# A change to a kernel

A Trainium2 kernel in Tile. Each change is traced through the code before it is run; then its result is given, and at the end why.

## The inputs

From the reference program:

~~~python
D_MODEL = 1024
BATCH = 1
SEQ = 256
DEPTH = 1
GRID_W = 64
CTX_LEN = 256
ATTN_WIDTH = 512
N_HEADS = 8
N_KV_HEADS = 2
HEAD_DIM = ATTN_WIDTH // N_HEADS
KV_REP = N_HEADS // N_KV_HEADS
KV_WIDTH = N_KV_HEADS * HEAD_DIM
CONV_WIDTH = D_MODEL - ATTN_WIDTH
CONV_HEADS = 8
CONV_K = 3
MIX_WIDTH = ATTN_WIDTH + CONV_WIDTH
IN_COLS = ATTN_WIDTH + 2 * KV_WIDTH + 3 * CONV_WIDTH
ROPE_THETA = 10000.0
ROPE_AXIS_DIM = HEAD_DIM // 2
ROPE_FREQS = ROPE_AXIS_DIM // 2
Q_BLOCK = 128
N_GROUPS = 4
EXPERTS_PER_GROUP = 8
N_EXPERTS = N_GROUPS * EXPERTS_PER_GROUP
TOP_K = 2
D_EXPERT = 768
MOE_BLOCK = 128
N_MOD = 6
EPS = 1e-6
N_META = 16
CHUNK = 128
PAD = CHUNK - N_META
RET_HEADS = 4
RET_DK = D_MODEL // RET_HEADS
RET_DV = 2 * RET_DK
SB_HEADS = D_MODEL // 64
SB_DH = 64
D_FF = -(-8 * D_MODEL // (3 * 256)) * 256
ROPE_BASE = 10000.0
NORM_EPS = 1e-6
GN_EPS = 1e-5
PROJ_WIDTH = sum(PROJ_SPLIT)
_drawn_inputs = setup_inputs
def setup_inputs(seed=0):
    out = dict(first_inputs(seed))
    for name, value in second_inputs(seed + 1).items():
        if name != "x":
            out[name + "_2"] = value
    return out
def setup_inputs(seed=0):
    import zlib
    import numpy as np
    out = dict(_drawn_inputs(seed))
    spreads = {}
    factors = {'norm1_g': 3.33,
     'q_norm_g': 8.0,
     'k_norm_g': 6.264,
     'attn_out_g': 4.248,
     'conv_out_g': 7.474,
     'norm2_g': 3.214,
     'norm_mix_post_2': 3.342,
     'norm_ffn_pre_2': 3.456,
     'norm_ffn_post_2': 4.617}
    for name, (base, spread) in spreads.items():
        noise = np.random.default_rng([zlib.crc32(name.encode()), seed]).standard_normal(out[name].shape)
        drawn = base * np.exp(spread * noise) if base else spread * noise
        out[name] = __import__('jax').numpy.asarray(drawn.astype(out[name].dtype))
    for name, factor in factors.items():
        out[name] = (out[name] * factor).astype(out[name].dtype)
    return out
~~~

## The kernel

This version passes the check below. Parts that the changes do not touch are left out, as marked.

~~~python
import math
from contextlib import ExitStack
import numpy as np
import concourse.bass as bass
import concourse.tile as tile
from concourse import mybir
from concourse._compat import with_exitstack
F32 = mybir.dt.float32
F32R = mybir.dt.float32r
BF = mybir.dt.bfloat16
AF = mybir.ActivationFunctionType
ALU = mybir.AluOpType
AX = mybir.AxisListType
PSUM = bass.MemoryType.PSUM
D = 1024
NE = 32
DE = 768
CAP = 32
EPS = 1e-6
GN_EPS = 1e-5
PIECE = 1536
FK = 2
FD = 0
YB = 1
HLB = 3
KP = 2
@with_exitstack
def block_pair_kernel(ctx: ExitStack, tc: tile.TileContext, A, out, dbg=None, stop=None):
    nc = tc.nc
    V, S, T, SP = nc.vector, nc.scalar, nc.tensor, nc.sync
    dbg = dbg or {}
    def dump(name, ap):
        if name in dbg:
            SP.dma_start(dbg[name], ap)
    const = ctx.enter_context(tc.tile_pool(name="const", bufs=1))
    mid_stack = ctx.enter_context(ExitStack())
    raw = ctx.enter_context(tc.tile_pool(name="raw", bufs=3))
    hlp = [None]
    cnt = [0]
    def nm(s):
        cnt[0] += 1
        return f"{s}_{cnt[0]}"
    def load_raw(src, n):
        t = raw.tile([128, 6144], F32, tag="raw", name=nm("raw"))
        SP.dma_start(t[:, :n], src)
        return t[:, :n]
    def split_w(ap, shape):
        n = int(np.prod(shape))
        h = hlp[0].tile([128, PIECE], F32R, tag="wh", name=nm("wh"))
        l = hlp[0].tile([128, PIECE], F32R, tag="wl", name=nm("wl"))
        pat = {1: "p (a) -> p a", 2: "p (a b) -> p a b"}[len(shape)]
        kw = {"a": shape[0]} if len(shape) == 2 else {}
        hv = h[:, :n].rearrange(pat, **kw) if len(shape) == 2 else h[:, :n]
        lv = l[:, :n].rearrange(pat, **kw) if len(shape) == 2 else l[:, :n]
        S.activation(hv, ap, AF.Copy)
        V.tensor_sub(lv, ap, hv)
        return hv, lv
    def const_load(name, shape, src=None, eng=None, pool=None):
        t = (pool or const).tile(shape, F32, tag=name, name=name, bufs=1)
        (eng or SP).dma_start(t, src if src is not None else A[name])
        return t
    def bcast_row(ap, n):
        return bass.AP(tensor=ap.tensor, offset=ap.offset, ap=[[0, 128], [1, n]])
    def rms_scale(pool, ss, m, n, P=128, eps=EPS):
        bf = 1 if m > 64 else 2
        v = pool.tile([P, m], F32, tag=f"rms_v{m}", name=nm("rv"), bufs=bf)
        r = pool.tile([P, m], F32, tag=f"rms_r{m}", name=nm("rr"), bufs=bf)
        t = pool.tile([P, m], F32, tag=f"rms_t{m}", name=nm("rt"), bufs=bf)
# ... lines 69 to 80 left out
    x_sb = const.tile([128, 2, D], F32, tag="x_sb", name="x_sb")
    mod_order = [0, 1, 2, 3]
    mid = mid_stack.enter_context(tc.tile_pool(name="mid", bufs=1, side="right"))
    AS = mid.tile([128, 2, D], F32, tag="AS", name="AS")
    ss2 = mid.tile([128, 2], F32, tag="ss2", name="ss2")
    A2b, sh2b = AS[:, 0], AS[:, 1]
    with ExitStack() as p1:
        big = p1.enter_context(tc.tile_pool(name="big", bufs=1, side="right"))
        sm = p1.enter_context(tc.tile_pool(name="sm", bufs=2, side="right"))
        hlp[0] = p1.enter_context(tc.tile_pool(name="hl1", bufs=2, side="right"))
        pacc = p1.enter_context(tc.tile_pool(name="pacc", bufs=2, space=PSUM))
        ptr = p1.enter_context(tc.tile_pool(name="ptr", bufs=2, space=PSUM))
        pms = p1.enter_context(tc.tile_pool(name="pms", bufs=2, space=PSUM))
        sc = sm.tile([128, 8, 2], F32, tag="sc", name="sc")
# ... lines 95 to 98 left out
        cst = const.tile([128, 8, 4], F32R, tag="cst", name="cst")
        S.activation(cst[:, :, 0:2], sc, AF.Copy)
        V.tensor_sub(cst[:, :, 2:4], sc, cst[:, :, 0:2])
        def mod_chunk(ci):
            rt = load_raw(A["w_mod"][ci], 4096)
            ps = pacc.tile([128, 512], F32, tag="pacc", name=nm("pm"))
# ... lines 105 to 110 left out
            m5 = sm.tile([5, 512], F32, tag="m5", name=nm("m5"), bufs=1)
# ... lines 112 to 114 left out
        def mod_bcast(ci, dst):
            m5 = mod_chunk(ci)
            pb = pms.tile([128, 512], F32, tag="pms", name=nm("pb"))
            T.matmul(pb, sel5[:, 2:130], m5, start=True, stop=True)
            return pb
        xnT = {}
        def norm_T(src, name, keep=None):
            dst = big.tile([128, 8, 256], F32, tag="T8", name="T" + name, bufs=2)
            for t in range(2):
                if keep is not None:
                    xt = keep[:, t, :]
                else:
                    xt = sm.tile([128, D], F32, tag="tokc", name=nm("tokc"), bufs=1)
                SP.dma_start(xt, src[t * 128:(t + 1) * 128, :])
                xn = sm.tile([128, D], F32, tag="xn", name=nm("xn"), bufs=1)
                ss = sm.tile([128, 1], F32, tag="ss", name=nm("ss"))
# ... lines 131 to 134 left out
                for g in range(2):
                    pt = ptr.tile([128, 4, 128], F32, tag="ptr", name=nm("pt"))
# ... lines 137 to 142 left out
        pcol = pms.tile([128, 16, 2], F32, tag="pcol", name="pcol", bufs=1)
# ... lines 144 to 148 left out
        cols = sm.tile([128, 16, 2], F32, tag="cols", name="cols", bufs=1)
# ... lines 150 to 153 left out
        for i, name in enumerate(("x", "c")):
            h = big.tile([128, 8, 256], F32R, tag="H" + name, name="H" + name)
            l = big.tile([128, 8, 256], F32R, tag="L" + name, name="L" + name)
# ... lines 157 to 166 left out
        qk_ps = [pacc.tile([128, 512], F32, tag="pacc", name=nm("pq")) for _ in range(2)]
        kv_ps = [pms.tile([128, 256], F32, tag="pms", name=nm("pkv")) for _ in range(2)]
        kvc_ps = [ptr.tile([128, 256], F32, tag="ptr", name=nm("pkc")) for _ in range(2)]
# ... lines 170 to 186 left out
        qs = big.tile([128, 2, 512], F32, tag="qs", name="qs")
        ks = big.tile([128, 4, 128], F32, tag="ks", name="ks")
        vs = big.tile([128, 4, 128], F32, tag="vs", name="vs")
        ssq = sm.tile([128, 24], F32, tag="ssq", name="ssq")
# ... lines 191 to 196 left out
        sqt = sm.tile([128, 1024], F32, tag="xn", name="sqt", bufs=1)
        S.activation(sqt, qs.rearrange("p t c -> p (t c)"), AF.Square)
        V.tensor_reduce(ssq[:, 0:16], sqt.rearrange("p (h d) -> p h d", d=64), axis=AX.X, op=ALU.add)
        sqk = sm.tile([128, 512], F32, tag="ropt", name="sqk", bufs=1)
# ... lines 201 to 209 left out
        def rope(xt, t, n):
            tmp = sm.tile([128, 512], F32, tag="ropt", name=nm("ropt"), bufs=1)
# ... lines 212 to 222 left out
        kT = big.tile([128, 512], F32, tag="kT", name="kT")
        qT = big.tile([128, 4, 256], F32, tag="qT", name="qT")
        for t in range(2):
            rope(ks[:, 2 + t], t, 128)
        pt = ptr.tile([128, 4, 128], F32, tag="ptr", name=nm("pt"))
# ... lines 228 to 230 left out
        for t in range(2):
            rope(qs[:, t], t, 512)
            pt = ptr.tile([128, 4, 128], F32, tag="ptr", name=nm("pt"))
# ... lines 234 to 241 left out
        cv = big.tile([128, 4, 256], F32, tag="cv", name="cv")
        pr_c = pms.tile([8, 256], F32, tag="pcol", name="pr_c", bufs=1)
        vpad = sm.tile([128, 258], F32, tag="vpad", name="vpad", bufs=1)
        V.memset(vpad, 0.0)
        for i in range(2):
            rt = load_raw(A["w_in"][1 + i], 6144)
            rv = rt.rearrange("p (k n) -> p k n", k=8)
            for cb in range(2):
                pcs = []
                for w3 in range(3):
                    c0 = w3 * 256 + cb * 128
                    wh, wl = split_w(rv[:, :, c0:c0 + 128], (8, 128))
                    ps = pacc.tile([128, 256], F32, tag="pacc", name=nm("pc"))
# ... lines 255 to 258 left out
                    if w3 < 2:
                        sb = sm.tile([128, 256], F32, tag=f"cv{w3}", name=nm("cvs"), bufs=1)
# ... lines 261 to 267 left out
                y = sm.tile([128, 256], F32, tag="cvq", name=nm("cvy"), bufs=1)
# ... lines 269 to 272 left out
                sq = sm.tile([128, 256], F32, tag="cvq", name=nm("cvq"), bufs=1)
                S.activation(sq, cv[:, ch], AF.Square)
                T.matmul(pr_c, selh[:, ch], sq, start=(ch == 0), stop=(ch == 3))
        mH = big.tile([128, 8, 256], F32R, tag="Hc", name="mH")
        mL = big.tile([128, 8, 256], F32R, tag="Lc", name="mL")
        def head_norm(src, pr, g, b0):
            r = rms_scale(sm, pr, 256, 1, P=8)
            for b in range(4):
                pb = pms.tile([128, 256], F32, tag="pms", name=nm("pb"))
                T.matmul(pb, selhT[:, b], r, start=True, stop=True)
                V.scalar_tensor_tensor(src[:, b], src[:, b], g[:, b:b + 1], pb, op0=ALU.mult, op1=ALU.mult)
            S.activation(mH[:, b0:b0 + 4], src, AF.Copy)
            V.tensor_sub(mL[:, b0:b0 + 4], src, mH[:, b0:b0 + 4])
        head_norm(cv, pr_c, cog, 4)
        aT = big.tile([128, 4, 256], F32, tag="qs", name="aT")
        for g in range(2):
            gp = slice(g * 64, (g + 1) * 64)
            for t in range(2):
                PT = big.tile([128, 4, 4, 128], F32, tag="T8", name=nm("PT"), bufs=2)
                for i in range(4):
                    ps = pacc.tile([128, 512], F32, tag="pacc", name=nm("psc"))
                    T.matmul(ps, qT[gp, i, t * 128:(t + 1) * 128], kT[gp, :], start=True, stop=True)
                    mx = sm.tile([128, 1], F32, tag="mx", name=nm("mx"))
                    V.tensor_reduce(mx, ps, axis=AX.X, op=ALU.max)
                    V.tensor_scalar(mx, mx, -0.125, None, op0=ALU.mult)
                    Pm = sm.tile([128, 512], F32, tag="Pm", name=nm("Pm"))
                    sm_ = sm.tile([128, 1], F32, tag="smx", name=nm("smx"))
# ... lines 300 to 302 left out
                    pt = ptr.tile([128, 4, 128], F32, tag="ptr", name=nm("pt"))
# ... lines 304 to 309 left out
                po = pacc.tile([64, 4, 128], F32, tag="pacc", name=nm("po"))
# ... lines 311 to 314 left out
        pr_a = pms.tile([8, 256], F32, tag="pcol", name="pr_a", bufs=1)
        for b in range(4):
            sq = sm.tile([128, 256], F32, tag="cvq", name=nm("cvq"), bufs=1)
# ... lines 318 to 322 left out
        gt1b = big.tile([128, D], F32, tag="Lx", name="gt1b")
        n2g = sm.tile([128, D], F32, tag="tokc", name="n2g", bufs=1)
# ... lines 325 to 334 left out
        pss = [pacc.tile([128, 512], F32, tag="pacc", name=nm("pw")) for _ in range(2)] + \
              [ptr.tile([128, 512], F32, tag="ptr", name=nm("pw")) for _ in range(2)]
        for half, kb in ((0, 4), (1, 0)):
            rt = load_raw(A["w_out"][1 - half], 4096)
            for k in range(4):
                wh, wl = split_w(rt[:, k * 1024:(k + 1) * 1024], (1024,))
                first, last = (half == 0 and k == 0), (half == 1 and k == 3)
                for t in range(2):
                    tk = slice(t * 128, (t + 1) * 128)
# ... lines 344 to 347 left out
        for t in range(2):
            for n in range(2):
                cs = slice(n * 512, (n + 1) * 512)
                tm = sm.tile([128, 512], F32, tag="ropt", name=nm("tm"), bufs=1)
                V.tensor_mul(tm, pss[2 * t + n], gt1b[:, cs])
                V.tensor_add(x_sb[:, t, cs], x_sb[:, t, cs], tm)
            sq = sm.tile([128, D], F32, tag="xn", name=nm("sq"), bufs=1)
# ... lines 355 to 357 left out
    mo = moe_stack.enter_context(tc.tile_pool(name="mo", bufs=1))
    ps = moe_stack.enter_context(tc.tile_pool(name="ps", bufs=4, space=PSUM))
    def ps2(shape, dt=F32):
        n = int(np.prod(shape[1:]))
        t = ps.tile([128, 1024 * (1 if dt == F32 else 2)], dt, tag="ps", name=nm("ps"))
        v = t[:shape[0], :n]
        if len(shape) == 3:
            v = v.rearrange("p (a b) -> p a b", a=shape[1])
        return v
    xb = [mo.tile([128, 2, D], BF, tag=f"xb{i}", name=f"xb{i}") for i in range(3)]
    Pm = mo.tile([128, 2, NE, 2, CAP], BF, tag="Pm", name="P1h")
    wslot = mo.tile([128, NE // 2], F32, tag="wslot", name="wslot")
    W = mo.tile([128, 2, NE], F32, tag="W", name="W")
    W_over = mo.tile([128, 2, NE], F32, tag="W_over", name="W_over")
    cmax = mo.tile([128, 1], mybir.dt.int32, tag="cmax", name="cmax")
    idb = const.tile([128, 128], BF, tag="idb", name="idb")
    V.tensor_copy(idb, ident)
    with ExitStack() as rs:
        ro = rs.enter_context(tc.tile_pool(name="ro", bufs=1, side="right"))
# ... lines 377 to 380 left out
        tri = ro.tile([128, 128], BF, tag="tri", name="tri")
        trif = const_load("tri_lt", [128, 128], pool=ro)
        V.tensor_copy(tri, trif)
        oneb = ro.tile([128, 128], BF, tag="oneb", name="oneb")
        V.memset(oneb, 1.0)
        onef = ro.tile([128, 1], F32, tag="onef", name="onef")
        V.memset(onef, 1.0)
        hx2 = ro.tile([128, 2, D], F32, tag="hx2", name="hx2")
        res = ro.tile([128, 2, D], F32, tag="res", name="res")
        hx2T = ro.tile([128, 8, 256], F32, tag="hx2T", name="hx2T")
# ... lines 391 to 403 left out
        lgT = ro.tile([36, 256], F32, tag="lgT", name="lgT")
# ... lines 405 to 408 left out
        lg = ro.tile([128, 2, 36], F32, tag="lg", name="lg")
# ... lines 410 to 415 left out
        def small(shape, name, dt=F32):
            return ro.tile([128] + shape, dt, tag=name, name=name)
        def bc(ap, n):
            return ap[:, :, None].to_broadcast([128, 2, n])
        def first_max(vals, n, name, mx):
            V.tensor_reduce(mx, vals, axis=AX.X, op=ALU.max)
            eq = small([2, n], name + "q")
            V.tensor_tensor(eq, vals, bc(mx, n), op=ALU.is_ge)
            V.tensor_tensor(eq, eq, rev[:, None, 8 - n:].to_broadcast([128, 2, n]), op=ALU.mult)
            m2 = small([2], name + "m")
            V.tensor_reduce(m2, eq, axis=AX.X, op=ALU.max)
            oh = small([2, n], name + "o")
            V.tensor_tensor(oh, eq, bc(m2, n), op=ALU.is_equal)
            return oh
# ... lines 430 to 462 left out
        SEL = small([2, NE], "SEL")
# ... lines 464 to 467 left out
        rp = ps2([128, 3, NE])
        T.matmul(rp[:, 0], tri, SELb[:, 0], start=True, stop=True)
        T.matmul(rp[:, 1], oneb, SELb[:, 0], start=True, stop=False)
        T.matmul(rp[:, 1], tri, SELb[:, 1], start=False, stop=True)
        T.matmul(rp[:, 2], oneb, SELb[:, 0], start=True, stop=False)
        T.matmul(rp[:, 2], oneb, SELb[:, 1], start=False, stop=True)
        rank = small([2, NE], "rank")
        V.tensor_copy(rank, rp[:, 0:2])
        cm = small([1], "cm")
        V.tensor_reduce(cm, rp[:, 2], axis=AX.X, op=ALU.max)
        V.tensor_copy(cmax, cm)
        V.scalar_tensor_tensor(W_over, rank, float(CAP), W, op0=ALU.is_ge, op1=ALU.mult)
        rk2 = small([2, NE], "rk2")
        V.scalar_tensor_tensor(rk2, SEL, -4096.0, rank, op0=ALU.mult, op1=ALU.add)
        PW = res.rearrange("p t (e s) -> p t e s", e=NE)
        wp = ps2([128, NE // 2])
        for t in range(2):
            for d in range(2):
                V.tensor_tensor(Pm[:, t, :, d], iom[:, None, :].to_broadcast([128, NE, CAP]),
                                rk2[:, t, :, None].to_broadcast([128, NE, CAP]), op=ALU.is_equal)
            V.tensor_tensor(PW[:, t], Pm[:, t, :, 0], W[:, t, :, None].to_broadcast([128, NE, CAP]), op=ALU.mult)
        for e in range(NE):
            for d in range(2):
                for t in range(2):
                    T.matmul(wp[(e % 2) * 64 + d * 32:(e % 2) * 64 + d * 32 + 32, e // 2:e // 2 + 1],
                             PW[:, t, e], onef, start=(t == 0), stop=(t == 1),
                             tile_position=(0, (e % 2) * 64 + d * 32))
        V.tensor_copy(wslot, wp)
    mid_stack.close()
    dump("W", W)
    mw = moe_stack.enter_context(tc.tile_pool(name="mw", bufs=1, reuse_waits="tile"))
    hlp[0] = moe_stack.enter_context(tc.tile_pool(name="hl2", bufs=HLB, reuse_waits="tile"))
    acc = mw.tile([128, 2, D], F32, tag="acc", name="acc")
    gt2b = mw.tile([128, D], F32, tag="gt2b", name="gt2b")
    NK = 8 - FK
    X4s = [mw.tile([128, max(FK, 1), 2, 64], F32, tag=f"X4{i}", name=f"X4{i}") for i in range(2)]
    for i in range(2):
        V.memset(X4s[i], 0.0)
    def gather(p):
        px = ps2([128, 8, 64])
        for j in range(8):
            for t in range(2):
                for b in range(3):
                    xv = xb[b][:, t].rearrange("p (q j) -> p j q", j=8)
                    T.matmul(px[:, j], xv[:, j], Pm[:, t, 2 * p:2 * p + 2, 0, :],
                             start=(t == 0 and b == 0), stop=(t == 1 and b == 2))
        X = mw.tile([128, NK, 2, 64], F32R, tag="X", name=nm("X"), bufs=2)
        X4 = X4s[p % 2]
        pe = px.rearrange("p j (e s) -> p j e s", e=2)
        S.activation(X[:, :, :, 0:32], pe[:, 0:NK], AF.Copy)
        V.tensor_sub(X[:, :, :, 32:64], pe[:, 0:NK], X[:, :, :, 0:32])
        if FK:
            S.activation(X4[:, :, :, 0:32], pe[:, NK:8], AF.Copy)
        pst = ps2([128, 256], BF)
        for t in range(2):
            T.transpose(pst[:, t * 128:(t + 1) * 128],
                        Pm[:, t, 2 * p:2 * p + 2].rearrange("p e d s -> p (e d s)"), idb)
        ST = mw.tile([128, 256], F32R, tag="ST", name=nm("ST"), bufs=3)
        S.activation(ST, pst, AF.Copy)
        return X, X4, ST
    def expert_in(rt, XX, half, GU, which):
        X, X4, _ = XX
        po = ps2([64, 2, 512])
        rv = rt.rearrange("p (k n) -> p k n", k=8)
        for k in range(FK):
            for n in range(2):
                T.matmul(po[:, n, 0:384], X4[:, k, half, :], rv[:, NK + k, n * 384:(n + 1) * 384],
                         start=(k == 0), stop=False)
        for q in range(NK // KP):
            wh, wl = split_w(rv[:, KP * q:KP * q + KP], (KP, 768))
            for k in range(KP):
                kk = KP * q + k
                for w in (wh, wl):
                    for n in range(2):
                        T.matmul(po[:, n, 0:384], X[:, kk, half, :], w[:, k, n * 384:(n + 1) * 384],
                                 start=(kk == 0 and not FK and w is wh), stop=(kk == NK - 1 and w is wl))
        S.activation(GU[half * 64:half * 64 + 64, which].rearrange("p (n f) -> p n f", n=2), po[:, :, 0:384], AF.Copy)
    last_silu = [None]
    def expert_mid(GU):
        sums = []
        for which in range(2):
            gv = GU[:, which].rearrange("p (f b) -> p b f", b=6)
            pt = ps2([128, 6, 128])
            for b in range(6):
                T.transpose(pt[:, b], gv[:, b], ident)
            sv = mw.tile([128, 12, 32], F32, tag=f"sv{which}", name=nm("sv"), bufs=1 + which)
            V.tensor_reduce(sv, pt.rearrange("p b (e h s) -> p (b e) s h", e=2, h=2), axis=AX.X, op=ALU.add)
            sums.append(sv)
        sg, su = sums
        last_silu[0] = S.activation(sg, sg, AF.Silu)
        V.tensor_mul(su, sg, su)
        st = mw.tile([128, 12, 64], F32R, tag="st", name=nm("st"), bufs=2)
        S.activation(st[:, :, 0:32], su, AF.Copy)
        V.tensor_sub(st[:, :, 32:64], su, st[:, :, 0:32])
        return st, su
    def expert_out(rt, sts, half, yq):
        st, su = sts
        po = ps2([64, 2, 512])
        rv = rt.rearrange("p (b n) -> p b n", b=6)
        NB = 6 - FD
        for n in range(2):
            for g in range(0, NB, 3):
                gn = min(3, NB - g)
                wh, wl = split_w(rv[:, g:g + gn, n * 512:(n + 1) * 512], (gn, 512))
                for b in range(gn):
                    bb = g + b
                    for w in (wh, wl):
                        T.matmul(po[:, n], st[:, 2 * bb + half, :], w[:, b],
                                 start=(bb == 0 and w is wh), stop=(bb == NB - 1 and w is wl))
            for b in range(NB, 6):
                T.matmul(po[0:32, n], su[:, 2 * b + half, :], rv[:, b, n * 512:(n + 1) * 512],
                         start=False, stop=(b == 5), skip_group_check=True)
        S.activation(yq[half * 64:half * 64 + 64].rearrange("p (n f) -> p n f", n=2), po, AF.Copy)
    def scale_out(yq, p):
        yH = mw.tile([128, D], F32R, tag="yH", name=nm("yH"), bufs=YB)
        yL = mw.tile([128, D], F32R, tag="yL", name=nm("yL"), bufs=YB)
        S.activation(yH, yq, AF.Copy, scale=wslot[:, p:p + 1])
        V.scalar_tensor_tensor(yL, yq, wslot[:, p:p + 1], yH.bitcast(F32), op0=ALU.mult, op1=ALU.subtract)
        return yH, yL
    def scatter(ys, first):
        for t in range(2):
            po = ps2([128, 2, 512])
            for i, (ST, yH, yL) in enumerate(ys):
                for w in (yH, yL):
                    for n in range(2):
                        T.matmul(po[:, n], ST[:, t * 128:(t + 1) * 128], w[:, n * 512:(n + 1) * 512],
                                 start=(i == 0 and w is yH), stop=(i == len(ys) - 1 and w is yL))
            pf = po.rearrange("p n f -> p (n f)")
            if first:
                V.tensor_copy(acc[:, t], pf)
            else:
                V.tensor_add(acc[:, t], acc[:, t], pf)
    wg = A["w_gate"].rearrange("e (p j) f -> e p (j f)", j=8)
    wu = A["w_up"].rearrange("e (p j) f -> e p (j f)", j=8)
    wd = A["w_down"].rearrange("e (p b) n -> e p (b n)", b=6)
    NP = NE // 2
    chunks = []
    for p in range(NP + 1):
        for i in range(2):
            if p < NP:
                chunks += [wg[2 * p + i], wu[2 * p + i]]
            if p:
                chunks.append(wd[2 * p - 2 + i])
    ahead = []
    def next_load():
        return ahead.pop(0) if ahead else load_raw(chunks.pop(0), 6144)
    def over_capacity():
        xT = [mw.tile([128, 4, 256], F32, tag=tag, name="ov" + tag, bufs=YB) for tag in ("yH", "yL")]
        for t in range(2):
            x = mw.tile([128, D], F32, tag="yq", name=nm("ovr"))
            V.tensor_add(x, xb[0][:, t], xb[1][:, t])
            V.tensor_add(x, x, xb[2][:, t])
            xv = x.rearrange("p (q j) -> p j q", j=8)
            pt = ps2([128, 8, 128])
            for j in range(8):
                T.transpose(pt[:, j], xv[:, j], ident)
            for g in range(2):
                V.tensor_copy(xT[g][:, :, t * 128:(t + 1) * 128], pt[:, 4 * g:4 * g + 4])
        with tc.For_i(0, NE, 1) as e:
            wc = mw.tile([128, 2], F32, tag="wc", name="wc")
            V.tensor_copy(wc[:, :, None], W_over[:, :, bass.ds(e, 1)])
            hT = mw.tile([128, 6, 256], F32, tag="GU", name="ovh", bufs=2)
            for b in range(6):
                pg = []
                for w, tag in (("w_gate", "wh"), ("w_up", "wl")):
                    wt = hlp[0].tile([128, PIECE], F32, tag=tag, name=nm("ov" + tag))
                    wv = wt[:, :1024].rearrange("p (j f) -> p j f", j=8)
                    SP.dma_start(wv, A[w][bass.ds(e, 1), :, b * 128:(b + 1) * 128]
                                 .rearrange("o (p j) f -> p (o j) f", j=8))
                    po = ps2([128, 256])
                    for k in range(8):
                        T.matmul(po, wv[:, k], xT[k // 4][:, k % 4], start=(k == 0), stop=(k == 7))
                    pg.append(po)
                S.activation(hT[:, b], pg[0], AF.Silu)
                V.tensor_mul(hT[:, b], hT[:, b], pg[1])
            py = [ps2([128, 2, 512]) for _ in range(2)]
            for b in range(6):
                wt = hlp[0].tile([128, PIECE], F32, tag="wh" if b % 2 else "wl", name=nm("ovd"))
                SP.dma_start(wt[:, :D], A["w_down"][bass.ds(e, 1), b * 128:(b + 1) * 128, :]
                             .rearrange("o p n -> p (o n)"))
                for t in range(2):
                    for n in range(2):
                        T.matmul(py[t][:, n], hT[:, b, t * 128:(t + 1) * 128], wt[:, n * 512:(n + 1) * 512],
                                 start=(b == 0), stop=(b == 5))
            for t in range(2):
                V.scalar_tensor_tensor(acc[:, t], py[t].rearrange("p n f -> p (n f)"), wc[:, t:t + 1], acc[:, t],
                                       op0=ALU.mult, op1=ALU.add)
    nxt = gather(0)
    prev = None
    ys = []
    for p in range(NP + 1):
        XX = nxt
        if p < NP:
            GU = mw.tile([128, 2, DE], F32, tag="GU", name=nm("GU"), bufs=2)
        if prev:
            yq = mw.tile([128, D], F32, tag="yq", name=nm("yq"))
        for half in range(2):
            if p < NP:
                for which in range(2):
                    expert_in(next_load(), XX, half, GU, which)
            if half == 0 and p + 1 < NP:
                nxt = gather(p + 1)
            if prev:
                expert_out(next_load(), prev[0], half, yq)
        if prev:
            ys.append((prev[1],) + scale_out(yq, p - 1))
            if len(ys) == YB:
                scatter(ys, p == YB)
                ys = []
        if p < NP:
            prev = (expert_mid(GU), XX[2])
        if p == NP // 2:
            for _ in range(3):
                ahead.append(load_raw(chunks.pop(0), 6144))
            top = nc.values_load(cmax[0:1, 0:1], min_val=0, max_val=256)
            with tc.If(top > CAP):
                over_capacity()
    dump("moe", acc)
    for ci in range(2):
        cs = slice(ci * 512, (ci + 1) * 512)
        rt = load_raw(A["w_mod"][10 + ci], 4096)
        pm = ps2([4, 512])
        for q in range(4):
            h, l = split_w(rt[:, q * 1024:(q + 1) * 1024].rearrange("p (k n) -> p k n", k=2), (2, 512))
            for k in range(2):
                kk = 2 * q + k
                T.matmul(pm, cst[:, kk, :], h[:, k], start=(kk == 0), stop=False)
                T.matmul(pm, cst[:, kk, :], l[:, k], start=False, stop=(kk == 7))
        m5 = mw.tile([5, 512], F32, tag="m5", name=nm("m5"))
        SP.dma_start(m5[4:5, :], A["b_mod"][10 + ci:11 + ci, :])
        V.tensor_copy(m5[:4], pm)
        pb = ps2([128, 512])
        T.matmul(pb, sel5[:, 2:130], m5, start=True, stop=True)
        S.activation(gt2b[:, cs], pb, AF.Copy)
    for t in range(2):
        V.tensor_mul(acc[:, t], acc[:, t], gt2b)
        V.tensor_add(x_sb[:, t], x_sb[:, t], acc[:, t])
    moe_stack.close()
    with tc.issue_after(last_silu[0].ins):
        S.preload_act_table_set("natural_log_exp_and_others")
    s2 = ctx.enter_context(tc.tile_pool(name="s2", bufs=1, reuse_waits="tile"))
    hlp[0] = ctx.enter_context(tc.tile_pool(name="hl3", bufs=2, reuse_waits="tile"))
    pp_pool = ctx.enter_context(tc.tile_pool(name="pp", bufs=8, space=PSUM, reuse_waits="tile"))
    def pp(shape):
        t = pp_pool.tile([128, 512], F32, tag="pp", name=nm("pp"))
        n = int(np.prod(shape[1:]))
        v = t[:shape[0], :n]
        return v.rearrange("p (a b) -> p a b", a=shape[1]) if len(shape) == 3 else v
    rowg = s2.tile([128, D], F32, tag="rowg", name="rowg_f")
    SP.dma_start(rowg, bcast_row(A["final_g"], D))
    gmix = const_load("norm_mix_pre_2", [128, 8], pool=s2)
    gffn = const_load("norm_ffn_pre_2", [128, 8], pool=s2)
    hT = s2.tile([128, 8, 272], F32R, tag="hH", name="h2H")
    hTl = s2.tile([128, 8, 272], F32R, tag="hL", name="h2L")
    mst = s2.tile([128, 8, 4, 16], F32R, tag="mst", name="mst")
    def sumsq(src, P, junk_name):
        junk = s2.tile([128, D], F32, tag="junk", name=nm(junk_name))
        ss = s2.tile([128, 1], F32, tag="ss1", name=nm("ss1"), bufs=2)
        S.activation(junk[:P], src, AF.Square, accum_out=ss[:P])
        return junk, ss
    def norm_to_T(src, P, gains, c0):
        xn, ss = sumsq(src, P, "xn2")
        r = rms_scale(s2, ss[:P], 1, D, P=P)
        V.tensor_scalar(xn[:P], src, r, None, op0=ALU.mult)
        for g in range(2):
            pt = pp([128, 4, P])
            for j in range(4):
                jj = 4 * g + j
                T.transpose(pt[:, j], xn[:P, jj * 128:(jj + 1) * 128], ident[:P, :P])
            for j in range(4):
                jj = 4 * g + j
                gc = gains[:, jj:jj + 1]
                S.activation(hT[:, jj, c0:c0 + P], pt[:, j], AF.Copy, scale=gc)
                V.scalar_tensor_tensor(hTl[:, jj, c0:c0 + P], pt[:, j], gc, hT[:, jj, c0:c0 + P].bitcast(F32),
                                       op0=ALU.mult, op1=ALU.subtract)
    meta = s2.tile([16, D], F32, tag="meta", name="meta")
    SP.dma_start(meta, A["meta_tokens_2"])
    norm_to_T(meta, 16, gmix, 0)
    for i in range(2):
        V.tensor_copy(mst[:, :, i], hT[:, :, 0:16])
        V.tensor_copy(mst[:, :, 2 + i], hTl[:, :, 0:16])
    for t in range(2):
        _, ss = sumsq(x_sb[:, t], 128, "sq1")
        r = rms_scale(s2, ss, 1, D)
        V.scalar_tensor_tensor(x_sb[:, t], x_sb[:, t], r, rowg, op0=ALU.mult, op1=ALU.mult)
        norm_to_T(x_sb[:, t], 128, gmix, 16 + 128 * t)
    dump("fb", x_sb)
    def proj_T(rv, c0, x0, n, K=8, act=None, po=None, st=True, sp=True):
        aH, aL = act if act else (hT, hTl)
        wh, wl = split_w(rv[:, :, c0:c0 + 128], (K, 128))
        po = pp([128, n]) if po is None else po
        for k in range(K):
            T.matmul(po, wh[:, k], aH[:, k, x0:x0 + n], start=(st and k == 0), stop=False)
            T.matmul(po, wh[:, k], aL[:, k, x0:x0 + n], start=False, stop=False)
            T.matmul(po, wl[:, k], aH[:, k, x0:x0 + n], start=False, stop=(sp and k == K - 1))
        return po
    def proj_tok(rv, c0, n, with_meta):
        po = [pp([128, n]) for _ in range(2)]
        pm = pp([64, n]) if with_meta else None
        kp = 1024 // n
        for q in range(8 // kp):
            wh, wl = split_w(rv[:, q * kp:(q + 1) * kp, c0:c0 + n], (kp, n))
            for k in range(kp):
                kk = q * kp + k
                f, l = kk == 0, kk == 7
                for t in range(2):
                    tk = slice(16 + t * 128, 144 + t * 128)
                    T.matmul(po[t], hT[:, kk, tk], wh[:, k], start=f, stop=False)
                    T.matmul(po[t], hT[:, kk, tk], wl[:, k], start=False, stop=False)
                    T.matmul(po[t], hTl[:, kk, tk], wh[:, k], start=False, stop=l)
                if with_meta:
                    ml = mst[:, kk].rearrange("p a b -> p (a b)")
                    T.matmul(pm, ml, wh[:, k], start=f, stop=False)
                    T.matmul(pm, ml, wl[:, k], start=False, stop=l)
        return po, pm
    yret = s2.tile([128, 8, 256], F32, tag="yret", name="yret")
    ysb = s2.tile([128, 8, 256], F32, tag="ysb", name="ysb")
    with ExitStack() as rs:
        rp_ = rs.enter_context(tc.tile_pool(name="rp", bufs=1, reuse_waits="tile"))
        cosr = const_load("cosr", [128, 272], pool=rp_)
        sinr = const_load("sinr", [128, 272], pool=rp_)
        dx = const_load("dx", [128, 4, 384], pool=rp_)
        dm = const_load("dm", [16, 4, 256], pool=rp_)
        def rot(pa, pb, c0, n, name):
            o = rp_.tile([128, 2, 272], F32, tag=name, name=nm(name))
            t1 = rp_.tile([128, 272], F32, tag="rt1", name=nm("rt1"))
            t2 = rp_.tile([128, 272], F32, tag="rt2", name=nm("rt2"))
            c, s_ = cosr[:, c0:c0 + n], sinr[:, c0:c0 + n]
            V.tensor_mul(t1[:, :n], pa, c)
            V.tensor_mul(t2[:, :n], pb, s_)
            V.tensor_sub(o[:, 0, :n], t1[:, :n], t2[:, :n])
            t1 = rp_.tile([128, 272], F32, tag="rt1", name=nm("rt1"))
            t2 = rp_.tile([128, 272], F32, tag="rt2", name=nm("rt2"))
            V.tensor_mul(t1[:, :n], pa, s_)
            V.tensor_mul(t2[:, :n], pb, c)
            V.tensor_add(o[:, 1, :n], t1[:, :n], t2[:, :n])
            return o
        for h in range(4):
            rv = load_raw(A["w_ret"][h, 0], 6144).rearrange("p (k n) -> p k n", k=8)
            rw = load_raw(A["w_ret"][h, 1], 6144).rearrange("p (k n) -> p k n", k=8)
            q = rot(proj_T(rv, 0, 16, 256), proj_T(rv, 128, 16, 256), 16, 256, "rq")
            k = rot(proj_T(rv, 256, 0, 272), proj_T(rv, 384, 0, 272), 0, 272, "rk")
            vt = rp_.tile([128, 2, 512], F32, tag="vt", name=nm("vt"))
            vm = rp_.tile([32, 512], F32, tag="vm", name=nm("vm"))
            for hf, (src, c0) in enumerate(((rv, 512), (rw, 0))):
                cs = slice(hf * 256, (hf + 1) * 256)
                po, pm = proj_tok(src, c0, 256, True)
                for t in range(2):
                    S.activation(vt[:, t, cs], po[t], AF.Copy)
                V.tensor_copy(vm[:, cs], pm[32:64])
                V.tensor_add(vm[:, cs], vm[:, cs], pm[0:32])
            po, _ = proj_tok(rw, 256, 512, False)
            sg = rp_.tile([128, 2, 512], F32, tag="sg", name=nm("sg"))
            for t in range(2):
                S.activation(sg[:, t], po[t], AF.Exp, scale=-1.0)
                V.tensor_scalar(sg[:, t], sg[:, t], 1.0, None, op0=ALU.add)
                V.reciprocal(sg[:, t], sg[:, t])
                V.tensor_mul(sg[:, t], sg[:, t], po[t])
            sc = rp_.tile([128, 384], F32, tag="sc", name=nm("sc"))
            scm = rp_.tile([16, 256], F32, tag="scm", name=nm("scm"))
            px, pm = pp([128, 384]), pp([16, 256])
            for d in range(2):
                T.matmul(px[:, 0:256], k[:, d, 16:144], q[:, d, 0:256], start=(d == 0), stop=(d == 1))
            for d in range(2):
                T.matmul(px[:, 256:384], k[:, d, 144:272], q[:, d, 128:256], start=(d == 0), stop=(d == 1))
            for d in range(2):
                T.matmul(pm, k[:, d, 0:16], q[:, d, 0:256], start=(d == 0), stop=(d == 1))
            V.tensor_mul(sc, px, dx[:, h])
            V.tensor_mul(scm, pm, dm[:, h])
            yH = rp_.tile([128, 4, 256], F32R, tag="yrH", name=nm("yrH"))
            yL = rp_.tile([128, 4, 256], F32R, tag="yrL", name=nm("yrL"))
            for t in range(2):
                py = pp([128, 512])
                T.matmul(py, scm[:, t * 128:(t + 1) * 128], vm[0:16], start=True, stop=False)
                T.matmul(py, sc[:, t * 128:(t + 1) * 128], vt[:, 0], start=False, stop=(t == 0))
                if t == 1:
                    T.matmul(py, sc[:, 256:384], vt[:, 1], start=False, stop=True)
                bs = rp_.tile([128, 6], F32, tag="bs", name=nm("bs"), bufs=2)
                mv = rp_.tile([128, 2], F32, tag="mv", name=nm("mv"), bufs=2)
                V.bn_stats(bs, py)
                V.bn_aggr(mv, bs)
                r = rms_scale(s2, mv[:, 1:2], 1, 1, eps=GN_EPS)
                y = rp_.tile([128, 512], F32, tag="y", name=nm("y"), bufs=2)
                V.tensor_scalar(y, py, mv[:, 0:1], r, op0=ALU.subtract, op1=ALU.mult)
                V.tensor_mul(y, y, sg[:, t])
                pt = pp([128, 4, 128])
                for b in range(4):
                    T.transpose(pt[:, b], y[:, b * 128:(b + 1) * 128], ident)
                S.activation(yH[:, :, t * 128:(t + 1) * 128], pt, AF.Copy)
                V.tensor_sub(yL[:, :, t * 128:(t + 1) * 128], pt, yH[:, :, t * 128:(t + 1) * 128])
            ro_ = load_raw(A["w_ret_out_2"][h], 4096).rearrange("p (k n) -> p k n", k=4)
            for cb in range(8):
                po = proj_T(ro_, cb * 128, 0, 256, K=4, act=(yH, yL))
                if h == 0:
                    S.activation(yret[:, cb], po, AF.Copy)
                else:
                    V.tensor_add(yret[:, cb], yret[:, cb], po)
    dump("yret", yret)
    with ExitStack() as rs:
        bp = rs.enter_context(tc.tile_pool(name="bp", bufs=1, reuse_waits="tile"))
        lt = const_load("low_tri", [128, 128], pool=bp)
        ut = const_load("tri_lt2", [128, 128], src=A["tri_lt"], pool=bp)
        ltm = const_load("low_tri_m", [128, 128], pool=bp)
        onh = const_load("ones_h", [128, 4, 128], pool=bp)
        one = bp.tile([128, 128], F32, tag="one", name="one")
        V.memset(one, 1.0)
        mask2 = ut[:, None, :].to_broadcast([128, 2, 128])
        def ends(ap):
            return ap.rearrange("p (a b) -> p a b", b=128)[:, 0::2]
        def log_sig(z, n, name, bufs):
            e = bp.tile([128, n], F32, tag=name + "e", name=nm("e"), bufs=bufs)
            sp_ = bp.tile([128, n], F32, tag=name + "s", name=nm("s"), bufs=bufs)
            S.activation(e, z, AF.Abs)
            S.activation(e, e, AF.Exp, scale=-1.0)
            S.activation(e, e, AF.Ln, bias=1.0)
            V.scalar_tensor_tensor(sp_, z, 0.0, e, op0=ALU.max, op1=ALU.add)
            V.tensor_sub(e, z, sp_)
            return sp_, e
        for g in range(4):
            rv = load_raw(A["w_sb"][g], 6144).rearrange("p (k n) -> p k n", k=8)
            q = bp.tile([128, 2, 256], F32, tag="sq", name=nm("sq"))
            k = bp.tile([128, 2, 272], F32, tag="sk", name=nm("sk"))
# ... lines 890 to 893 left out
            vt = bp.tile([128, 2, 256], F32, tag="svt", name=nm("svt"))
            vs_ = bp.tile([32, 256], F32, tag="svs", name=nm("svs"))
            vm = bp.tile([128, 64], F32, tag="svm", name=nm("svm"))
# ... lines 897 to 938 left out
            yH = bp.tile([128, 2, 256], F32R, tag="ysH", name=nm("ysH"))
            yL = bp.tile([128, 2, 256], F32R, tag="ysL", name=nm("ysL"))
# ... lines 941 to 966 left out
    def add_normed(po, rg, t):
        ss = s2.tile([128, 2], F32, tag="ss2b", name=nm("ss2b"), bufs=2)
        junk = s2.tile([128, D], F32, tag="junk", name=nm("jk"))
        for n in range(2):
            S.activation(junk[:, n * 512:(n + 1) * 512], po[n], AF.Square, accum_out=ss[:, n:n + 1])
        V.tensor_add(ss[:, 0:1], ss[:, 0:1], ss[:, 1:2])
        r = rms_scale(s2, ss[:, 0:1], 1, D)
        tm = s2.tile([128, D], F32, tag="junk", name=nm("tm"))
        for n in range(2):
            cs = slice(n * 512, (n + 1) * 512)
            V.scalar_tensor_tensor(tm[:, cs], po[n], r, rg[:, cs], op0=ALU.mult, op1=ALU.mult)
        V.tensor_add(x_sb[:, t], x_sb[:, t], tm)
    with ExitStack() as rs:
        gp = rs.enter_context(tc.tile_pool(name="gp", bufs=1, reuse_waits="tile"))
        mH = gp.tile([128, 8, 256], F32R, tag="mH", name="m2H")
        mL = gp.tile([128, 8, 256], F32R, tag="mL", name="m2L")
        rowm = gp.tile([128, D], F32, tag="rowm", name="rowm")
        SP.dma_start(rowm, bcast_row(A["norm_mix_post_2"], D))
        for c4 in range(4):
            rv = load_raw(A["w_gates"][c4], 4096).rearrange("p (k n) -> p k n", k=8)
            for c in range(2):
                cb = 2 * c4 + c
                ms = []
                for i, y in enumerate((yret, ysb)):
                    po = proj_T(rv, i * 256 + c * 128, 16, 256)
                    sg = gp.tile([128, 256], F32, tag=f"sg{i}", name=nm("sg"), bufs=2)
# ... lines 993 to 1005 left out
    NF = 22
    with ExitStack() as rs:
        fp = rs.enter_context(tc.tile_pool(name="fp", bufs=1, reuse_waits="tile"))
        fH = fp.tile([128, NF, 256], F32R, tag="fH", name="fH")
        fL = fp.tile([128, NF, 256], F32R, tag="fL", name="fL")
        rowm = fp.tile([128, D], F32, tag="rowm", name="rowf")
        SP.dma_start(rowm, bcast_row(A["norm_ffn_post_2"], D))
        off = 0
        for c in range(8):
# ... lines 1015 to 1018 left out
            for i in range(nb):
                fb = 3 * c + i
                pa = proj_T(rv, i * 128, 16, 256)
                sg = fp.tile([128, 256], F32, tag="fsg", name=nm("fsg"), bufs=2)
# ... lines 1023 to 1038 left out
def pack(inputs):
    g = {k: np.asarray(v) for k, v in inputs.items()}
    f = np.float32
    P = {}
# ... lines 1043 to 1093 left out
    P["w_ffn_out_2"] = g["w_ffn_out_2"].reshape(22, 128, D).transpose(1, 0, 2).reshape(128, 22 * D)
    half = 128
    inv = (f(10000.0) ** (-np.arange(half, dtype=f) / f(half))).astype(f)
    ang = inv[:, None] * np.arange(272, dtype=f)[None, :]
    P["cosr"], P["sinr"] = np.cos(ang), np.sin(ang)
# ... lines 1099 to 1114 left out
    P["rev8"] = np.tile(np.arange(8, 0, -1, dtype=f), (128, 1))
    P["iota_m"] = np.tile(np.arange(CAP, dtype=f) - f(4096), (128, 1))
# ... lines 1117 to 1124 left out
    colsi = np.tile(np.arange(64, dtype=f), 4)
# ... lines 1126 to 1139 left out
_OUT = ((1, 256, 1024), "float32")
def kernel(**inputs):
# ... lines 1142 to 1145 left out
    for name, a in pack(inputs).items():
        arrays[f"in_{name}"] = a
        aps[name] = nc.dram_tensor(f"in_{name}", a.shape, mybir.dt.from_np(a.dtype), kind="ExternalInput").ap()
    out = nc.dram_tensor("out", (256, 1024), F32, kind="ExternalOutput").ap()
# ... lines 1150 to 1154 left out
~~~

## The check

Each version is built for the chip and then run in the instruction-level simulator with its race detector on. The run must end, and the outputs must be finite and agree with the reference within bounds. A version can fail by a data race, a semaphore race, a deadlock, NaN or inf, wrong values, a read of memory that it has not written, or a refusal by the build. The simulator fills memory that was never written with NaN and refuses most reads of bytes that still belong to an earlier tile. Tile gives a tile its slot at its first write; tiles of one tag take their slots in the order in which the code first writes them, while other ready work may be reordered; a deadlock over slots is found when the kernel is built.

## Change 1, to the kernel above

~~~diff
--- before.py
+++ after.py
@@ -665,23 +665,28 @@
             if p < NP:
                 for which in range(2):
                     expert_in(next_load(), XX, half, GU, which)
-            if half == 0 and p + 1 < NP:
-                nxt = gather(p + 1)
+            if half == 0:
+                if ys:
+                    scatter(ys, p == 2)
+                    ys = []
+                if p + 1 < NP:
+                    nxt = gather(p + 1)
+            elif p < NP:
+                cur = (expert_mid(GU), XX[2])
             if prev:
                 expert_out(next_load(), prev[0], half, yq)
         if prev:
             ys.append((prev[1],) + scale_out(yq, p - 1))
-            if len(ys) == YB:
-                scatter(ys, p == YB)
-                ys = []
-        if p < NP:
-            prev = (expert_mid(GU), XX[2])
+        prev = cur
         if p == NP // 2:
+            scatter(ys, False)
+            ys = []
             for _ in range(3):
                 ahead.append(load_raw(chunks.pop(0), 6144))
             top = nc.values_load(cmax[0:1, 0:1], min_val=0, max_val=256)
             with tc.If(top > CAP):
                 over_capacity()
+    scatter(ys, False)
     dump("moe", acc)
     for ci in range(2):
         cs = slice(ci * 512, (ci + 1) * 512)
~~~

### Trace

1. The diff, in order.
 - In `half == 0`, `scatter(ys, p == 2)` now runs before `gather(p + 1)`. It touches `ST`, `yH`, `yL`, `acc` and PSUM tag `ps`.
 - In `half == 1`, `cur = (expert_mid(GU), XX[2])` runs before `expert_out` of that half. It touches `GU`, `sv0`, `sv1`, `st` and `ps`.
 - The end-of-trip scatter under `len(ys) == YB` goes away, and so does the end-of-trip `expert_mid`. `prev = cur` replaces the latter.
 - At `p == NP // 2`, `scatter(ys, False)` and `ys = []` come before the loads and the `If`.
 - After the loop, `scatter(ys, False)` is added before `dump("moe", acc)`.

2. Names by hand, NP = 16.
 - p=0: `prev` is None and `ys` is empty. Half 0 runs two `expert_in` and gather(1). Half 1 runs two `expert_in`, then binds `cur` to pair 0. `prev = cur`.
 - p=1: half 0 has empty `ys`, so no scatter; gather(2) and `expert_out` of pair 0 follow. Half 1 sets `cur` to pair 1, while `expert_out(next_load(), prev[0], half, yq)` still uses pair 0, because `prev` changes only after the half loop. `scale_out(yq, 0)` is paired with `prev[1]`, the ST of pair 0.
 - p=16: the `elif p < NP` branch is false, so `cur` stays bound from p=15 and the last `prev = cur` has no reader. No name is read before it is bound.

3. Is every pair scattered exactly once, and is `acc` written before it is added to? Pair 0 enters `ys` at the end of p=1 and is scattered in p=2 with `first` true, so `V.tensor_copy(acc[:, t], pf)` writes both halves of `acc`. Pairs 1 to 6 are scattered in p=3 to p=8, half 0. Pair 7 enters at the end of p=8 and is flushed there. At p=9 `ys` is empty, so nothing is repeated. Pair 8 goes out at p=10, pair 14 at p=16, and pair 15 enters at the end of p=16 and is scattered after the loop. That is 16 pairs, with only the first as a copy. `p == 2` is the right index now that the scatter is one trip later.

4. Does the longer life of `ST` overrun `bufs=3`? Pair p's ST is written by gather(p) in trip p-1 and is now read by the scatter in trip p+2, half 0. In that trip gather(p+3) writes a new ST. With p=0: at trip 2 the tiles for pairs 0, 1 and 2 hold all three slots, and gather(3) needs one. The scatter of pair 0 stands before `nxt = gather(p + 1)` in the code, so the slot's release depends only on earlier instructions. At trip 9 there is no scatter, but pair 7 was flushed in trip 8; the live ones are pairs 8 and 9, and gather(10) takes the third. At trip 16 no gather runs. Three slots suffice because of that line order.

5. `yH` and `yL` have `bufs=YB`, which is 1. `scale_out` in trip p writes a new pair; the old pair's last readers are the matmuls of the scatter in half 0 of the same trip, which stand earlier. Trip 2: pair 0's yH is read in half 0, and pair 1's yH is written at the end. So one slot serves. `yq`, one slot, is first written by the half 0 `expert_out` in trip p, and its previous tile was read by `scale_out` in trip p-1.

6. Could `over_capacity` meet a held `yH` slot? It allocates `xT` under tags "yH" and "yL" with one slot each. With pair 7 still unscattered the slots would be held by tiles read later, a cycle. The added `scatter(ys, False)` before the `If` ends those reads. The next `scale_out`, in trip 9, comes after the `If`. Its `x` under "yq" follows the `scale_out` of trip 8, which has already read that tile. Its `hT` under "GU" takes one of two slots whose tiles, GU of trips 7 and 8, are finished after their `expert_mid`. It also adds into `acc`, which has been written since trip 2.

7. `expert_mid` inside half 1: is GU complete? Both `expert_in` calls of half 0 wrote partitions 0 to 63 and those of half 1 write 64 to 127, for `which` 0 and 1, all before `cur = ...`. The transposes read all 128 partitions of columns that have been written.

8. `st`, `bufs=2`: in trip p the new `st` is written while pair p-1's is still to be read by `expert_out` of half 1. Pair p-2's was last read in trip p-1. Two are live, two exist. `sv0` has one slot and is read only inside `expert_mid`. `sv1` has two, and with FD = 0, `range(NB, 6)` is empty, so `su` is not read by `expert_out`.

9. PSUM tag `ps` has four tiles of 4 KiB, exactly the 16 KiB of a partition. Does the new order keep more than four live? Every `po`, `px`, `pst` and `pt` is evacuated within the function that makes it: the `po` of `expert_in` by its activation, the two `pt` of `expert_mid` by their reduces, and the scatter's `po` by the copy or add. Nothing in PSUM spans the moved calls. Inside `over_capacity`, two `pg` and two `py` reach at most four, and the flush holds none. The Trainium skill's PSUM page warns that `first_mm` clears bits over the bank of its own quadrants; each new tile here has its own two banks and each group lies within one bank, so the moved groups cannot clear another tile's bits.

10. Load order: `chunks` lists wg, wu, wd per `i`. The `next_load` calls remain gate, up, down per half, since neither `expert_mid` nor `scatter` loads anything. The three `ahead` loads at p=8 follow all nine earlier raw reads of interest, so the three `raw` slots free from earlier code.

11. Could the slots still form a cycle across tags? From steps 4 to 9, every new tile in code order needs only tiles whose last access is earlier in the code. The earliest unissued instruction can therefore always proceed, and reordering by the scheduler keeps the first-write order within a tag.

12. Does the last reader of `acc` come after all additions? `V.tensor_mul(acc[:, t], acc[:, t], gt2b)` follows the final scatter in the code and is the same tile, so Tile orders it. `last_silu[0]` still names the Silu of p=15; the ScalarE work emitted after it in trip 15 and later is Copy only, and the Trainium skill's ScalarE page lists copy in every table set.

13. No operand, shape, tag or buffer count changes, so no space or legality question opens. The riskiest new access is gather(p + 1) taking the third `ST` slot while pair p-2's ST waits for its delayed scatter. It is closed by `scatter(ys, p == 2)` standing before `nxt = gather(p + 1)`. The second is `xT` in "yH", closed by the flush at p=8. The forecast is a pass.

Verdict before the run: it passes the check (chance of passing: 94 in 100).

### Result

The version passed the check.

## Why change 1 passed

A near version deadlocked:

~~~text
DeadlockException: Deadlock detected!
Tile m5_1499_8296 (needed by I-8297, InstDMACopy from kernel.py::700) is waiting for a slot of tag 'm5' of pool 'mw' (bufs=1); all of that tag's slots are held by m5_1487_8255.
Tile ovyH_5397 (needed by I-5396, BassTileConditionalBlock from kernel.py::685) is waiting for a slot of tag 'yH' of pool 'mw' (bufs=1); all of that tag's slots are held by yH_947_5372.
Tile raw_1019_5824 (needed by I-5825, InstDMACopy from kernel.py::45) is waiting for a slot of tag 'raw' of pool 'raw' (bufs=3); all of that tag's slots are held by raw_949_5376, raw_950_5378, raw_951_5380.
[cut]
~~~

From that version to this one:

~~~diff
--- before.py
+++ after.py
@@ -680,4 +680,6 @@
         prev = cur
         if p == NP // 2:
+            scatter(ys, False)
+            ys = []
             for _ in range(3):
                 ahead.append(load_raw(chunks.pop(0), 6144))
~~~

The risky point is the `If` at `p == NP // 2`. Delaying each scatter to the next trip means that pair 7's `yH` and `yL`, written by `scale_out(yq, p - 1)` at the end of p=8, are still unread when `over_capacity` is reached. That function allocates `xT` under the tags "yH" and "yL", each with `bufs=YB`, which is 1.

The two lines `scatter(ys, False)` and `ys = []` before the loads make the last reads of those tiles earlier than the block, so the slots can be released.

The near version lacks exactly these two lines. Its message says that `ovyH_5397`, needed by the `BassTileConditionalBlock` I-5396, waits for tag 'yH' (bufs=1), held by `yH_947_5372`. There the scatter that reads that tile stood in p=9, after the `If`; the block waits for the scatter, and the scatter stands behind the block. The waits on 'raw' (held by three tiles, likely the three `ahead` loads) and on 'm5' are likely followers of this one.

That the tag has one slot, and which tile holds it, comes from the code's `bufs` and from the message; that a slot is freed only after its tile's last access is how the tile pools work, and the message does not state it.

On a chip. No chip run of this version is shown, and a pass in the simulator leaves that open.

The trace in hindsight. The forecast was right, and step 6 decided it: it named the cycle on "yH" and the added flush that prevents it, which the near version's message bears out. Step 4, on the three `ST` slots, was closed by line order, and the pass agrees. Step 13 ranks that `ST` access as riskiest and the `xT` one second; the run's evidence points to `xT`.

One count is false, in step 10, though the step's conclusion stands: "follow all nine earlier raw reads of interest". By the end of p=8 the loop has taken 4 loads at p=0 and 6 in each of p=1 to p=8, 52 in all; the slots needed are those of the last three, whose readers are already in the code. The pass settles the doubts over slots, `acc` and `prev`.

To carry over. When a change delays the last read of a single-buffered tile past a conditional block, check whether the block allocates under the same tag; if it does, a read that stands before the block lets the slot be released for it, as the flush before `over_capacity` does here.
